# A change to a kernel

A Trainium2 kernel in raw Bass. Each change is traced through the code before it is run; then its result is given, and at the end why.

## The inputs

From the reference program:

~~~python
D_MODEL = 2048
BATCH = 1
SEQ = 256
DEPTH = 1
DEC_BATCH = 8
DEC_SEQ = 8
PAST_LEN = 2048
PAGE_SIZE = 128
MIX_WIDTH = D_MODEL
LRU_WIDTH = MIX_WIDTH // 2
LRU_HEADS = 8
LRU_BLOCK = LRU_WIDTH // LRU_HEADS
CONV_W = 4
LRU_C = 8.0
ATTN_WIDTH = MIX_WIDTH - LRU_WIDTH
HEAD_DIM = 128
N_HEADS = ATTN_WIDTH // HEAD_DIM
N_KV_HEADS = 2
GROUP = N_HEADS // N_KV_HEADS
WINDOW = 128
ROPE_THETA = 10000.0
D_FF = 5504
N_MOD = 9
EPS = 1e-6
NEG = -1e30
IN_SPLITS = (LRU_WIDTH, 2 * LRU_WIDTH, 2 * LRU_WIDTH + N_HEADS * HEAD_DIM,
             2 * LRU_WIDTH + (N_HEADS + N_KV_HEADS) * HEAD_DIM)
IN_COLS = 2 * LRU_WIDTH + (N_HEADS + 2 * N_KV_HEADS) * HEAD_DIM
kernel_name = 'hymba_rglru_swa_macaron_step'
_drawn_inputs = setup_inputs
def setup_inputs(seed: int = 0) -> dict:
    key = jax.random.key(seed)
    ks = iter(jax.random.split(key, 40))
    f32 = jnp.float32
    L = DEPTH
    def nrm(shape, scale):
        return jax.random.normal(next(ks), shape, f32) * scale
    u = jax.random.uniform(next(ks), (L, LRU_WIDTH), f32, 0.9, 0.999)
    return {
        'x_prompt': nrm((BATCH, SEQ, D_MODEL), 1.0),
        'x_sample': nrm((DEC_BATCH, DEC_SEQ, D_MODEL), 1.0),
        'c_prompt': nrm((BATCH, D_MODEL), 1.0),
        'c_sample': nrm((DEC_BATCH, D_MODEL), 1.0),
        'state_conv': nrm((L, DEC_BATCH, CONV_W - 1, LRU_WIDTH), 1.0),
        'state_lru': nrm((L, DEC_BATCH, LRU_WIDTH), 0.5),
        'cache_k_win': nrm((L, DEC_BATCH, WINDOW, N_KV_HEADS, HEAD_DIM), 1.0),
        'cache_v_win': nrm((L, DEC_BATCH, WINDOW, N_KV_HEADS, HEAD_DIM), 1.0),
        'ada_w': nrm((L, D_MODEL, N_MOD * D_MODEL), 0.5 * D_MODEL ** -0.5),
        'ada_b': nrm((L, N_MOD * D_MODEL), 0.02),
        'norm_ffn1': 1.0 + nrm((L, D_MODEL), 0.05),
        'norm_mix': 1.0 + nrm((L, D_MODEL), 0.05),
        'norm_ffn2': 1.0 + nrm((L, D_MODEL), 0.05),
        'ffn1_w_gate': nrm((L, D_MODEL, D_FF), D_MODEL ** -0.5),
        'ffn1_w_up': nrm((L, D_MODEL, D_FF), D_MODEL ** -0.5),
        'ffn1_w_down': nrm((L, D_FF, D_MODEL), D_FF ** -0.5),
        'w_in': nrm((L, D_MODEL, IN_COLS), D_MODEL ** -0.5),
        'conv_w': nrm((L, CONV_W, LRU_WIDTH), CONV_W ** -0.5),
        'conv_b': nrm((L, LRU_WIDTH), 0.02),
        'lru_w_a': nrm((L, LRU_HEADS, LRU_BLOCK, LRU_BLOCK), LRU_BLOCK ** -0.5),
        'lru_b_a': nrm((L, LRU_HEADS, LRU_BLOCK), 0.02),
        'lru_w_x': nrm((L, LRU_HEADS, LRU_BLOCK, LRU_BLOCK), LRU_BLOCK ** -0.5),
        'lru_b_x': nrm((L, LRU_HEADS, LRU_BLOCK), 0.02),
        'lru_lambda': jnp.log(u) - jnp.log1p(-u),
        'attn_sinks': nrm((L, N_HEADS), 1.0),
        'w_out': nrm((L, MIX_WIDTH, D_MODEL), MIX_WIDTH ** -0.5),
        'ffn2_w_gate': nrm((L, D_MODEL, D_FF), D_MODEL ** -0.5),
        'ffn2_w_up': nrm((L, D_MODEL, D_FF), D_MODEL ** -0.5),
        'ffn2_w_down': nrm((L, D_FF, D_MODEL), D_FF ** -0.5),
        'norm_final': 1.0 + nrm((D_MODEL,), 0.05),
    }
def setup_inputs(seed=0):
    import zlib
    import numpy as np
    out = dict(_drawn_inputs(seed))
    spreads = {}
    factors = {'norm_ffn1': 7.835, 'norm_ffn2': 7.506, 'lru_b_a': 8.0, 'lru_b_x': 8.0, 'attn_sinks': 8.0}
    for name, (base, spread) in spreads.items():
        noise = np.random.default_rng([zlib.crc32(name.encode()), seed]).standard_normal(out[name].shape)
        drawn = base * np.exp(spread * noise) if base else spread * noise
        out[name] = __import__('jax').numpy.asarray(drawn.astype(out[name].dtype))
    for name, factor in factors.items():
        out[name] = (out[name] * factor).astype(out[name].dtype)
    return out
~~~

## The kernel

This version passes the check below. Parts that the changes do not touch are left out, as marked.

~~~python
from contextlib import ExitStack
import concourse.bass as bass
from concourse import mybir
ALU = mybir.AluOpType
ACT = mybir.ActivationFunctionType
AX = mybir.AxisListType
F32 = mybir.dt.float32
F32R = mybir.dt.float32r
P = 128
D = 2048
KB = D // P
SEQ = 256
NB = 8
DS = 8
SAMP = NB * DS
T = SEQ + SAMP
NC_ = NB + 1
D_FF = 5504
FB = D_FF // P
CB = 8
# ... lines 21 to 26 left out
NKV = 2
# ... lines 28 to 35 left out
MODS = 8
SPLIT = 4
UNIT = 1024
# ... lines 39 to 61 left out
X_F2 = X_OUT + KB
H_BASE = (0, KB, 3 * KB)
Q = KB // 4
IN_TURN = ((0, 0), (0, 1), (1, 0), (1, 1))
SIDE_BY_SIDE = ((0, 0), (1, 0), (0, 1), (1, 1))
X_MOVES = 10
WARM_UP, WARM_HEAD = 22, 10
EARLY = (11, 13)
SUMMED = (None, 0, KB - 1, 2 * KB - 2)
SET_UP = 2
def mixer_plan():
    order = [(24 + kv, "k", kv, 0) for kv in range(NKV)] + [(26 + kv, "v", kv, 0) for kv in range(NKV)]
    for kv in range(NKV):
        order += [(16 + GRP * kv + h, "q", kv, h) for h in range(GRP)]
        for h in range(GRP):
            order += [(GRP * kv + h, "x", kv, h), (LH + GRP * kv + h, "y", kv, h)]
    groups, gates, freed, by = [], {}, [], {"V": G_MIX, "A": 0}
    for _, kind, kv, h in order:
        groups.append(G_MIX + len(freed))
        of_head = {"x": h - 1 if h else None, "y": h if h == GRP - 1 else None}.get(kind)
        if of_head is not None:
            gates[GRP * kv + of_head] = G_MIX + len(freed) + 1
        for _ in range(3 if of_head is not None else 1):
            who = "A" if kind in "xy" else "V"
            by[who] += 1
            freed.append((who, by[who]))
    return [o[0] for o in order], [o[1:] for o in order], groups, gates, freed
MIX_ORDER, MIX_KIND, MIX_GROUP, GATE_GROUP, MIX_FREED = mixer_plan()
def act_count(kind, head):
    if kind == "gates":
        return MIX_FREED[GATE_GROUP[head] + 1 - G_MIX][1]
    kv, h = divmod(head, GRP)
    return MIX_FREED[MIX_GROUP[MIX_KIND.index((kind, kv, h))] - G_MIX][1]
def tail_plan():
    order = [(0, 1, 2) if q % 2 == 0 else (1, 0, 2) for q in range(4)]
    places, by, done = {}, {"A": 0, "V": 0}, {}
    for q in range(4):
        for i, t in enumerate(order[q]):
            who = "A" if (3 * q + i) % 2 == 0 else "V"
            by[who] += 1
            done[q, t] = (who, by[who])
            places[q, t] = (4, 5, 6, 0, 1, 2, 3)[(3 * q + i) % 7]
    return order, places, done
Y_ORDER, Y_BANK, Y_DONE = tail_plan()
TOK_DMAS = 2 + 2 * NB
C_NORM, C_CW, C_CB, C_BA, C_BX, C_LAM, C_ADAB = 0, 64, 96, 104, 112, 120, 128
C_SCONV = C_ADAB + N_MOD * KB
C_SLRU = C_SCONV + NB * 3 * LH
N_PRM = C_SLRU + NB * LH
INS = ['x_prompt', 'x_sample', 'c_prompt', 'c_sample', 'cache_k_win', 'cache_v_win', 'ada_units',
# ... lines 112 to 118 stand in the diff
        ('k_sample', (1, NB, WIN, NKV, P)), ('v_sample', (1, NB, WIN, NKV, P))]
def build(nc, io):
    ctx = ExitStack()
    with ctx:
        def sb(name, shape, dt=F32):
            return ctx.enter_context(nc.sbuf_tensor(name, shape, dt))
        def sem(name):
            return ctx.enter_context(nc.semaphore(name))
        raw = sb("raw", [P, RAW, UNIT])
        mod_raw = sb("mod_raw", [P, MODS // 2, UNIT])
        hi = sb("hi", [P, SPLIT, UNIT], F32R)
        lo = sb("lo", [P, SPLIT, UNIT], F32R)
        x = sb("x", [P, KB, T])
        with nc.sbuf_tensor("h_hi", [P, KB, T], F32R) as h_hi, nc.sbuf_tensor("h_lo", [P, KB, T], F32R) as h_lo:
            pass
        h_free = sb("h_free", [P, 2 * KB * T])
        mod = sb("mod", [P, N_MOD * KB, NC_])
        prm = sb("prm", [P, N_PRM])
        ident = sb("ident", [P, P])
        ones = sb("ones", [P, P])[:, :]
        c_t = sb("c_t", [P, KB, 32])
        small = sb("small", [P, 96])
        with nc.sbuf_tensor("a_hi", [P, CB, T], F32R) as a_hi, nc.sbuf_tensor("a_lo", [P, CB, T], F32R) as a_lo:
            pass
        work = sb("work", [P, 18500])
        def carve(at, *shape):
            n = 1
            for s in shape:
                n *= s
            v = work[:, at:at + n]
            if len(shape) == 2:
                v = v.rearrange("p (a b) -> p a b", b=shape[1])
            if len(shape) == 3:
                v = v.rearrange("p (a b c) -> p a b c", b=shape[1], c=shape[2])
            return v, at + n
        at = 2 * CB * T
        silu_g, at = carve(at, 2, T)
        prod, at = carve(at, 2, T)
        xn, at = carve(at, 3, T)
        h_samp, at = carve(at, KB, SAMP)
        mod_row, at = carve(at, 256)
        rstd, at = carve(at, T)
        rms_t = rstd
        sum_sq, at = carve(at, T)
        diag, _ = carve(at, 3, P)
        sq, at = carve(at, 2, T)
        mod_raw_2, ffn_end = carve(at, MODS // 2, UNIT)
        part, _ = carve(0, 2, CB, T)
        prods = (prod, xn[:, 0:2, :], silu_g, prod)
        x_tok, _ = carve(0, 3, D)
        x_first = sq[:, 0:E, 0:SEQ]
        c_tok, _ = carve(3 * D, D)
        y_tok, _ = carve(0, 3, D)
# ... lines 172 to 174 left out
        ck_t, at = carve(at, NB, P)
        q_p, at = carve(at, GRP, SEQ)
        q_s, at = carve(at, NB, GRP, DS)
# ... lines 178 to 181 left out
        v_t, _ = carve(at, NKV, T)
        xb_p, at = carve(at, 3 + SEQ)
        xb_s, at = carve(at, NB, 3 + DS)
# ... lines 185 to 191 left out
        a_s, at = carve(at, NB, 1 + DS)
        u_p, at = carve(at, SEQ)
        u_s, at = carve(at, NB, 1 + DS)
        hs_p, at = carve(at, SEQ)
        hs_s, at = carve(at, NB, 1 + DS)
# ... lines 197 to 199 left out
        ck_tok, at = carve(at, NB, P)
        cv_tok, at = carve(at, NB, P)
# ... lines 202 to 206 left out
        mod_raw_3, _ = carve(early, MODS // 2, UNIT)
        st_rows = mod_raw_2[:, 0, 0:3 * P]
        mask_p = tables[:, 0:3 * P]
        mask_s = [tables[:, 3 * P + (P + SAMP) * b:3 * P + (P + SAMP) * (b + 1)] for b in range(2)]
# ... lines 211 to 273 left out
            sem, ("scored", "masked", "maxed", "exp_done", "probs_ready", "pt_turned", "pt_copied", "o_ready", "o_copied"))
        xc_ready, gates_ready, gate_acts, gel_z, gel_t, lru_done, state_saved = map(
            sem, ("xc_ready", "gates_ready", "gate_acts", "gel_z", "gel_t", "lru_done", "state_saved"))
        gelu_ready = sem("gelu_ready")
        early_hi = sem("early_hi")
        first_up = sem("first_up")
        xb_state = sem("xb_state")
        xg_ready, y_turned, y_copied, y_copied_2 = sem("xg_ready"), sem("y_turned"), sem("y_copied"), sem("y_copied_2")
        tok_ms, tok_part, tok_rms, tok_rstd = sem("tok_ms"), sem("tok_part"), sem("tok_rms"), sem("tok_rstd")
        st_turned, st_copied = sem("st_turned"), sem("st_copied")
        sp_ready, sp_exp = sem("sp_ready"), sem("sp_exp")
        act_chain, dve_chain, pool_chain = sem("act_chain"), sem("dve_chain"), sem("pool_chain")
        stored = sem("stored")
        cache_stored, state_stored = sem("cache_stored"), sem("state_stored")
        def plus(n, turns, per):
            return n if turns is None else turns * per + n
        def raw_slot(u):
            return raw[:, u % RAW, :]
        def mod_slot(n, group):
            if n < MODS // 2:
                return mod_raw[:, n, :]
            last = isinstance(group, int) and group == 34
            return (mod_raw_3 if last else mod_raw_2)[:, n - MODS // 2, :]
        def spare_slot(n, group):
            if group == 32:
                return h_free[:, n * UNIT:(n + 1) * UNIT]
            return work[:, n * UNIT:(n + 1) * UNIT] if n < 5 else beside_st[:, n - 5, :]
        def generation(group):
            return group - 1 if isinstance(group, int) and group > 32 else group
        def mod_count(group):
            return generation(group) * 16 + 16
        def hi_slot(u):
            return hi[:, u % SPLIT, :]
        def lo_slot(u):
            return lo[:, u % SPLIT, :]
        def bank(g):
            return acc[g % ACC]
        def sample(v):
            return v[:, SEQ:T].rearrange("p (b s) -> p b s", s=DS)
        def sample_part(n, k):
            if n == 0:
                return (k // E + 1, k + E) if k % E == 0 else None
            starts = (0, 1, Q, 2 * Q, 3 * Q)
            if k not in starts:
                return None
            i = starts.index(k)
            return PASSES + len(starts) * (n - 1) + i + 1, (starts + (KB,))[i + 1]
        def unit_floats(u):
            for first in (U_F1, U_F2):
                at = first + 4 * CH_U + TAIL * 4
                if at <= u < at + KB // 2:
# ... lines 325 to 334 stand in the diff
            def load(u, turns, name, unit, floats=UNIT):
                if u >= RAW or turns is not None:
                    sp.wait_ge(lo_done, plus(u - RAW + 1, turns, RAW))
                sp.dma_start(raw_slot(u)[:, 0:floats], io[name][bass.ds(unit * P, P), :]).then_inc(landed[u % RAW], 16)
            ada = io['ada_units']
            def mod_load(n, place, group):
                if isinstance(group, int) and group == 33:
                    sp.wait_ge(mod_used, 31 * MODS + n + 1)
                elif not isinstance(group, int) or group > 0:
                    sp.wait_ge(mod_used, group * MODS + (n + 1 - MODS))
                sp.dma_start(mod_slot(n, group), ada[bass.ds(place * (MODS * P) + n * P, P), :]).then_inc(mod_landed[n], 16)
            def spare_load(n, group):
                row = (group * MODS + n) * P
                sp.dma_start(spare_slot(n, group), ada[row:row + P, :]).then_inc(spare_landed[group == 35], 16)
            def ffn(u0, layer, with_mod):
                gate, up, down, down_tail = (f"ffn{layer}_{part}_units" for part in ("gate", "up", "down", "tail"))
                def up_pair(u, turns, block, group, ahead=1):
                    for n in range(8):
                        w, half = SIDE_BY_SIDE[n % 4]
                        load(u + n, turns, (gate, up)[w], block * 2 + 2 * (n // 4) + half)
                        if group is not None and 3 <= n < 7:
                            mod_load(n - 3, group + ahead, group + ahead)
                    if group is not None:
                        for n in range(4, MODS):
                            mod_load(n, group + ahead, group + ahead)
                def down_eight(u, turns, c, block, group):
                    for n in range(8):
                        load(u + n, turns, down, c * KB + block + n)
                        if group is not None and 3 <= n < 7:
                            mod_load(n - 3, group + 1, group + 1)
                    if group is not None:
                        for n in range(4, MODS):
                            mod_load(n, group + 1, group + 1)
                def chunk(u, turns, c, group, mod_up, mod_down):
                    with sp.Fori(0, 4) as i:
                        up_pair(u, turns + i * 2, c * CB + i * 2, group + i if mod_up else None)
                    u += CB * 4
                    with sp.Fori(0, 2) as i:
                        down_eight(u, turns + i * 2, c, i * CB, group + 4 + i if mod_down else None)
                def tail(u):
                    for s in range(TAIL):
                        for n in range(4):
                            load(u, None, (gate, up)[n // 2], (CHUNKS * CB + s) * 2 + n % 2)
                            u += 1
                    for n in range(KB // 2):
                        load(u, None, down_tail, n, TU)
                        u += 1
                    return u
                if with_mod:
                    with sp.Fori(1, 4) as c:
# ... lines 385 to 417 left out
            sp.dma_start(ident[:, :], io['identity']).then_inc(ident_in, 16)
            for t in range(2):
                sp.dma_start(x_tok[:, t, :], io['x_prompt'][0, t * P:(t + 1) * P, :]).then_inc(x_in[t], 16)
            sp.dma_start(x_tok[0:SAMP, 2, :], io['x_sample'].rearrange("b s n -> (b s) n")).then_inc(x_in[2], 16)
            head_group(0, range(MODS))
            for u in range(3):
                head_unit(u)
            head_group(1, range(MODS))
            for u in range(3, 7):
                head_unit(u)
            for e in range(1, PASSES):
                head_group(e + 1, range(6))
                head_unit(4 * e + 3)
                head_group(e + 1, range(6, MODS))
                for u in range(4 * e + 4, 4 * e + 7):
                    head_unit(u)
            for u in range(PASSES * 4 + 3, PASSES * 4 + KB):
                n = u - PASSES * 4
                head_unit(u)
                if n % 4 == 0:
                    head_group(8 + n // 4, range(MODS))
            head_group(12, range(MODS))
            ffn(U_F1, 1, True)
            for unit in range(8):
                load(U_MIX + unit, None, 'in_units', unit)
            for n in range(4, MIX_BLOCKS):
                for half in range(2):
                    load(U_MIX + 2 * n + half, None, 'in_units', 2 * n + half)
                if n == 6:
                    for part in range(MODS // 2):
                        mod_load(part, 34, 34)
                if n == 12:
                    sp.wait_ge(tok_ready, NKV)
                    sp.dma_start(io['v_prompt'][0, 0], tok[:, 1]).then_inc(tok_stored, 16)
                    sp.dma_start(io['k_prompt'][0, 0], tok[:, 3]).then_inc(tok_stored, 16)
                    for b in range(NB):
                        rows = slice(b * DS, (b + 1) * DS)
                        sp.dma_start(io['v_sample'][0, b, WIN - DS:], tok[rows, 2]).then_inc(tok_stored, 16)
                        sp.dma_start(io['k_sample'][0, b, WIN - DS:], tok[rows, 4]).then_inc(tok_stored, 16)
            for i in range(4):
                for unit in range(8 * i, 8 * (i + 1)):
                    load(U_OUT + unit, None, 'out_units', unit)
                if i == 2:
                    sp.wait_ge(masked, 12)
                    sp.wait_ge(o_ready, 12)
                    sp.wait_ge(gates_ready, LH)
                    for part in range(MODS // 2, MODS):
                        mod_load(part, 34, 34)
            sp.wait_ge(h_ready, 3 * KB)
            sp.wait_ge(state_saved, LH)
            for part in range(MODS):
                spare_load(part, 35)
            ffn(U_F2, 2, False)
            for q in range(4):
# ... lines 472 to 478 stand in the diff
            sp.wait_ge(stored, 12 * 16)
            sp.wait_ge(tok_stored, TOK_DMAS * 16)
            sp.wait_ge(cache_stored, 2 * 16)
            sp.wait_ge(state_stored, 5 * 16)
        @block.tensor
        def _(pe):
            mm = nc.tensor.matmul
            def turn(out, in_, n):
                return nc.tensor.transpose(out, in_, ident[0:n, 0:n])
            def arrive(u, turns):
                pe.wait_ge(lo_done, plus(u + 1, turns, RAW))
            def free_bank(g, gturns, freed_before=0):
                if g - ACC - freed_before >= 0 or gturns is not None:
                    pe.wait_ge(dve_freed, plus(g - ACC + 1 - freed_before, gturns, ACC))
            def products(out, u, j, cols, col, r_hi, r_lo, first, last):
                w_hi = hi_slot(u)[:, j * cols + col:j * cols + col + P]
                w_lo = lo_slot(u)[:, j * cols + col:j * cols + col + P]
                mm(out, w_hi, r_hi, start=first, stop=False)
                mm(out, w_hi, r_lo, start=False, stop=False)
                return mm(out, w_lo, r_hi, start=False, stop=last)
            def mod_unit(part, group):
                spare = isinstance(group, int) and group in (32, 35)
                if spare:
                    pe.wait_ge(spare_landed[group == 35], MODS * 16)
                else:
                    pe.wait_ge(mod_landed[part], mod_count(group))
                src = spare_slot(part, group) if spare else mod_slot(part, group)
                if part == 0 and not (isinstance(group, int) and group == 0):
                    pe.wait_ge(mod_row_ready, group)
                for j in range(2):
                    for h in range(2):
                        rows = slice(32 * (2 * j + h), 32 * (2 * j + h + 1))
                        last = mm(psum[rows, B_MOD, 0:256], c_t[:, 2 * part + j, :],
                                  src[:, j * 512 + h * 256:j * 512 + (h + 1) * 256], start=(part == 0), stop=(part == 7))
                last.then_inc(mod_used, 1)
            def mod_turn(group):
                pe.wait_ge(mod_row_ready, group + 1)
                if not isinstance(group, int) or group > 0:
                    pe.wait_ge(mod_done, group)
                for j in range(2):
                    last = turn(psum[:, B_MODT, j * P:(j + 1) * P], mod_row[:, j * P:(j + 1) * P], P)
                last.then_inc(mod_turned, 1)
            def warm_up(b, times):
                for _ in range(times):
                    mm(psum[:, b, 0:P], ones, ones, start=True, stop=True)
            pe.wait_ge(set_up, SET_UP)
            warm_up(B_NORM, WARM_UP)
            def turn_c():
                pe.wait_ge(c_silu, 1)
                for k in range(KB):
                    last = turn(psum[:, 5, NC_ * k:NC_ * (k + 1)], c_tok[0:NC_, k * P:(k + 1) * P], NC_)
                last.then_inc(c_turned, 1)
            def turn_x(t, b):
                per, width = (4, P) if t < 2 else (8, SAMP)
# ... lines 533 to 766 left out
            def token_major(kv):
# ... lines 768 to 776 left out
                turn(psum[0:SAMP, B_TOK, 3 * P:4 * P], v_t[:, kv, SEQ:T], P)
                turn(psum[0:SAMP, B_O, 0:P], k_t[:, kv, SEQ:T], P).then_inc(tok_turned, 1)
# ... lines 779 to 788 left out
            def scores(kv, t):
# ... lines 790 to 799 left out
                else:
# ... lines 801 to 804 left out
                    last = mm(out[:, P:P + SAMP], q_s[:, b0:b0 + 4, :, :].rearrange("p b g s -> p (b g s)"),
                              k_t[:, kv, SEQ:T], start=True, stop=True)
                last.then_inc(scored, 1)
            def turn_probs(kv, t):
# ... lines 809 to 818 left out
                else:
                    turn(out[:, 0:P], score[:, 0:P], P)
                    last = turn(out[0:SAMP, P:2 * P], score[:, P:P + SAMP], P)
                last.then_inc(pt_turned, 1)
            def values(kv, t):
# ... lines 824 to 834 left out
                else:
                    if t == GRP:
                        pe.wait_ge(cv_in, 16 * (kv + 1))
                    mm(out[:, 0:P], tok[0:SAMP, 2, kv, :], probs_t[0:SAMP, P:2 * P], start=True, stop=False)
# ... lines 839 to 908 left out
            def turn_y(q):
                for i, t in enumerate(Y_ORDER[q]):
                    n = 3 * q + i
                    rows = P if t < 2 else SAMP
# ... lines 913 to 917 left out
                    if n >= 7:
                        who, count = Y_DONE[(n - 7) // 3, Y_ORDER[(n - 7) // 3][(n - 7) % 3]]
                        pe.wait_ge(y_copied if who == "A" else y_copied_2, count)
# ... lines 921 to 925 left out
            def token_sums(src, b):
                for t in range(3):
                    rows = P if t < 2 else SAMP
# ... lines 929 to 939 left out
        def _(act):
# ... lines 941 to 954 left out
            act.dma_start(c_tok[0:1, :], io['c_prompt']).then_inc(c_in, 16)
            act.dma_start(c_tok[1:NC_, :], io['c_sample']).then_inc(c_in, 16)
# ... lines 957 to 965 left out
            def rms(n):
                act.wait_ge(ms_ready, n)
                run(rms_t, psum[:, B_NORM, 0:T], ACT.Sqrt, bias=eps, scale=1.0 / D).then_inc(rms_ready, 1)
# ... lines 969 to 994 left out
            run(rstd_tok, ms_tok, ACT.Sqrt, bias=eps, scale=1.0 / D).then_inc(first_rms, 1)
# ... lines 996 to 1142 left out
            def evacuate(n):
# ... lines 1144 to 1152 left out
                if kind == "x":
# ... lines 1154 to 1156 left out
                    run(xb_s[:, :, 3:3 + DS], sample(src), ACT.Copy).then_inc(act_freed, 1)
# ... lines 1158 to 1169 left out
            def gate_functions(kv, h):
# ... lines 1171 to 1174 left out
                chain(run(a_s[:, :, 1:1 + DS], sample(th_r), ACT.Exp, scale=m4, bias=m4))
# ... lines 1176 to 1184 left out
            def copy_probs(kv, t):
# ... lines 1186 to 1188 left out
                else:
                    run(probs_t[:, 0:P], psum[:, B_PT, 0:P], ACT.Copy)
                    run(probs_t[0:SAMP, P:2 * P], psum[0:SAMP, B_PT, P:2 * P], ACT.Copy).then_inc(pt_copied, 1)
            def copy_values(kv, t):
# ... lines 1193 to 1195 left out
                else:
                    for g in range(GRP):
                        src = psum[:, B_O, 0:P].rearrange("p (b g s) -> p g b s", g=GRP, s=DS)[:, g]
                        dst = mix[:, LH + GRP * kv + g, SEQ + 32 * (t - GRP):SEQ + 32 * (t - GRP + 1)]
                        last = run(dst.rearrange("p (b s) -> p b s", s=DS), src, ACT.Copy)
                    last.then_inc(o_copied, 1)
            def exponents(kv, t):
# ... lines 1203 to 1208 left out
                else:
                    run(score[:, 0:P + SAMP], score[:, 0:P + SAMP], ACT.Exp, bias=neg_top[:, 0:1], accum_out=den[:, 0:1])
# ... lines 1211 to 1262 left out
                if kind == "y" and h == GRP - 1:
                    gate_tanhs(kv, h)
                    if not last:
                        gate_functions(kv, h)
            early_operand()
            for n in range(2):
                finished(U_OUT + n)
                split(U_OUT + n + SPLIT)
            gate_functions(NKV - 1, GRP - 1)
            finished(U_OUT + 2)
            split(U_OUT + 2 + SPLIT)
            act.wait_ge(lru_done, LH)
            run(h_hi[:, KB - 1, :], mix[:, LH - 1, :], ACT.Copy).then_inc(h_hi_ready, LH)
            act.wait_ge(tok_stored, TOK_DMAS * 16)
            for n in range(3, 8):
                finished(U_OUT + n)
                split(U_OUT + n + SPLIT)
                if n >= 4:
                    square(n - 4, 2, x_done, X_OUT + n - 3)
            with act.Fori(1, 4) as i:
                for n in range(8):
                    finished(U_OUT + n, i * 2)
                    split(U_OUT + n + SPLIT, i * 2)
                    if n >= 4:
                        m = n - 4
                        act.wait_ge(x_done, i * 4 + X_OUT + m + 1)
                        act.wait_ge(summed, i * 4 + SUMMED[2] + m - 1)
                        run(sq[:, m % 2, :], x[:, bass.ds(i * 4 + m, 1), :].rearrange("p a n -> p (a n)"),
                            ACT.Square).then_inc(squared, 1)
                        if m == 2:
                            root_table()
            rms(2)
            copy_group(34)
            modulate(2, 6, 0, KB, U_F2)
            copy_group(35)
            act.wait_ge(st_turned, 1)
            run(st_rows[:, 0:2 * P], psum[:, B_PT, 0:2 * P], ACT.Copy)
            run(st_rows[0:32, 2 * P:3 * P], psum[0:32, B_PT, 2 * P:3 * P], ACT.Copy).then_inc(st_copied, 1)
            ffn(U_F2, G_F2, X_F2, 3, False)
            act.wait_ge(tok_part, 2)
            act.wait_ge(tok_ms, 2)
            for t in range(3):
                rows = P if t < 2 else SAMP
                last = run(rstd_tok[0:rows, t:t + 1], psum[0:rows, B_LAST, t:t + 1], ACT.Sqrt, bias=ms_tok[0:rows, t:t + 1],
                           scale=1.0 / D)
            last.then_inc(tok_rms, 1)
            act.wait_ge(tok_rstd, 1)
            for q in range(4):
                for i, t in enumerate(Y_ORDER[q]):
                    if Y_DONE[q, t][0] == "A":
                        act.wait_ge(y_turned, 3 * q + i + 1)
# ... lines 1314 to 1320 stand in the diff
        def _(dve):
            v = nc.vector
            chained = [0]
            def chain(instruction):
                chained[0] += 1
                instruction.then_inc(dve_chain, 1)
                dve.wait_ge(dve_chain, chained[0])
            def split(u, turns=None):
                n = unit_floats(u)
                dve.wait_ge(hi_done, plus(u + 1, turns, RAW))
                v.tensor_tensor(lo_slot(u)[:, 0:n], raw_slot(u)[:, 0:n], hi_slot(u)[:, 0:n],
                                ALU.subtract).then_inc(lo_done, 1)
            def finished(u, turns=None):
                dve.wait_ge(unit_done, plus(u + 1, turns, RAW))
            def add_mod(group):
                at = mod[:, bass.ds(group * 4, 4), :].rearrange("p (h c) n -> p h c n", c=2)
                bias = prm[:, bass.ds(group * 4 + C_ADAB, 4)].rearrange("p (h c) -> p h c", c=2)
                add_sums(group, at, bias)
            def add_pairs(group):
                blk = slice(E * group, E * (group + 1))
                at = mod[:, 0:2 * KB, :].rearrange("p (h k) n -> p h k n", h=2)[:, :, blk, :]
                bias = prm[:, C_ADAB:C_ADAB + 2 * KB].rearrange("p (h k) -> p h k", h=2)[:, :, blk]
                add_sums(group, at, bias)
            def add_sums(group, at, bias):
                src = psum[:, B_MODT, 0:2 * P].rearrange("p (c j h n) -> p j h c n", c=2, j=2, h=2)[:, :, :, :, 0:NC_]
                bias = bias.unsqueeze(3).broadcast_to((P, 2, 2, NC_))
                dve.wait_ge(mod_turned, group + 1)
                v.tensor_tensor(at, src[:, 0], bias, ALU.add).then_inc(mod_half, 1)
                dve.wait_ge(mod_half, group + 1)
                v.tensor_tensor(at, at, src[:, 1], ALU.add).then_inc(mod_done, 1)
            v.memset(x_tok[SAMP:P, 2, :], 0.0).then_inc(blank, 1)
            v.memset(c_t[:, :, NC_:32], 0.0)
            def copy_c():
                dve.wait_ge(c_turned, 1)
                src = psum[:, 5, 0:NC_ * KB].rearrange("p (k c) -> p k c", c=NC_)
                v.tensor_copy(c_t[:, :, 0:NC_], src).then_inc(c_ready, 1)
            def scale(n, vector, k0, blocks, groups):
                at = mod[:, KB * vector + k0:KB * vector + k0 + blocks, :]
                w = prm[:, C_NORM + KB * n + k0:C_NORM + KB * n + k0 + blocks].unsqueeze(2).broadcast_to((P, blocks, NC_))
                dve.wait_ge(mod_done, groups)
                v.scalar_tensor_tensor(out=at, in0=at, scalar=1.0, in1=w, op0=ALU.add, op1=ALU.mult).then_inc(scale_ready, 1)
            def normed(n, sc, k):
                dve.wait_ge(rstd_ready, n + 1)
                dve.wait_ge(scale_ready, k // E + 1 if n == 0 else PASSES + n)
                if k >= 3:
                    dve.wait_ge(h_ready, H_BASE[n] + k - 2)
                v.scalar_tensor_tensor(out=xn[:, k % 3, 0:SEQ], in0=x[:, k, 0:SEQ], scalar=mod[:, KB * sc + k, 0:1],
                                       in1=rstd[:, 0:SEQ], op0=ALU.mult, op1=ALU.mult).then_inc(xn_ready, 1)
            def lo_part(n, sh, k):
                part = sample_part(n, k)
                if part is not None:
# ... lines 1372 to 1379 left out
            def samples(n, sh, k):
# ... lines 1381 to 1383 left out
                out = part_q.rearrange("p k (b s) -> p k b s", s=DS)
                dve.wait_ge(samp_scaled, (n - 1) * 4 + k // Q + 1)
                chain(v.tensor_tensor(part_q, part_q, rstd[:, SEQ:T].unsqueeze(1).broadcast_to((P, blocks, SAMP)), ALU.mult))
                v.tensor_tensor(out, out, mod[:, KB * sh + k:KB * sh + end_k, 1:NC_].unsqueeze(3).broadcast_to((P, blocks, NB, DS)),
# ... lines 1388 to 1428 left out
            def move_x(t, b):
                per, width = (4, P) if t < 2 else (8, SAMP)
# ... lines 1431 to 1448 left out
            v.tensor_tensor(h_samp[:, 0:E, :], x[:, 0:E, SEQ:T], rstd[:, SEQ:T].unsqueeze(1).broadcast_to((P, E, SAMP)),
# ... lines 1450 to 1471 left out
            def take_pair(e, i, pair):
# ... lines 1473 to 1475 left out
                blk = slice(i // 2 * 4 + 2 * pair, i // 2 * 4 + 2 * pair + 2)
# ... lines 1477 to 1486 left out
            def multiply_pair(n):
                blk = slice(2 * n, 2 * n + 2)
# ... lines 1489 to 1491 left out
            def rest_of_pair(n):
                blk = slice(2 * n, 2 * n + 2)
# ... lines 1494 to 1536 left out
            def update(m, g, vector, before):
# ... lines 1538 to 1542 left out
                v.tensor_tensor(sample(prod[:, g % 2, :]), sample(src), gate[:, 1:NC_].unsqueeze(2).broadcast_to((P, NB, DS)),
# ... lines 1544 to 1667 left out
            conv_state = prm[:, C_SCONV:C_SCONV + NB * 3 * LH].rearrange("p (b j k) -> p b j k", j=3, k=LH)
            new_conv_s = st[:, 0:192].rearrange("p (b j k) -> p b j k", j=3, k=LH)
            new_conv_p = st[:, 256:280].rearrange("p (j k) -> p j k", k=LH)
            def first_tap(head):
# ... lines 1672 to 1679 left out
                v.tensor_copy(new_conv_s[:, :, :, head], xb_s[:, :, DS:DS + 3])
                v.tensor_copy(new_conv_p[:, :, head], xb_p[:, SEQ:SEQ + 3])
                v.tensor_scalar(xc[:, 0:SEQ], xb_p[:, 0:SEQ], w[0], b, ALU.mult, ALU.add)
                chain(v.tensor_scalar(sample(xc), xb_s[:, :, 0:DS], w[0], b, ALU.mult, ALU.add))
            def other_taps(head):
                xc = xc2[:, head % 2, :]
                w = [prm[:, C_CW + j * LH + head:C_CW + j * LH + head + 1] for j in range(CONV)]
                for j in range(1, CONV):
                    v.scalar_tensor_tensor(out=xc[:, 0:SEQ], in0=xb_p[:, j:j + SEQ], scalar=w[j], in1=xc[:, 0:SEQ],
                                           op0=ALU.mult, op1=ALU.add)
                    last = v.scalar_tensor_tensor(out=sample(xc), in0=xb_s[:, :, j:j + DS], scalar=w[j], in1=sample(xc),
# ... lines 1691 to 1694 left out
            def recurrence(head):
                dve.wait_ge(gate_acts, head + 1)
                v.scalar_tensor_tensor(out=root[:, 0:SEQ], in0=a_p, scalar=1.0, in1=root[:, 0:SEQ], op0=ALU.add, op1=ALU.mult)
                chain(v.scalar_tensor_tensor(out=sample(root), in0=a_s[:, :, 1:1 + DS], scalar=1.0, in1=sample(root),
# ... lines 1699 to 1703 left out
                v.tensor_copy(u_s[:, :, 0], prm[:, C_SLRU:C_SLRU + NB * LH].rearrange("p (b k) -> p b k", k=LH)[:, :, head])
                chain(v.tensor_tensor(u_s[:, :, 1:1 + DS], sample(root), sample(xc), ALU.mult))
# ... lines 1706 to 1713 left out
                v.scalar_tensor_tensor(out=sample(mix[:, head, :]), in0=sample(gel), scalar=0.5, in1=hs_s[:, :, 1:1 + DS],
                                       op0=ALU.mult, op1=ALU.mult).then_inc(lru_done, 1)
            def copy_tokens(kv):
# ... lines 1717 to 1721 left out
                v.tensor_copy(tok[0:SAMP, 2, kv, :], src[0:SAMP, 3 * P:4 * P])
                v.tensor_copy(tok[0:SAMP, 4, kv, :], psum[0:SAMP, B_O, 0:P]).then_inc(tok_ready, 1)
            def softmax_head(kv, t):
                job = 6 * kv + t
                dve.wait_ge(scored, job + 1)
                n, mask = (3 * P, mask_p) if t < GRP else (P + SAMP, mask_s[t - GRP])
# ... lines 1728 to 1739 left out
            def softmax_tail(kv, t):
# ... lines 1741 to 1748 left out
                else:
                    v.tensor_scalar(score[:, 0:P + SAMP], score[:, 0:P + SAMP], den[:, 0:1], None,
# ... lines 1751 to 1830 left out
            v.tensor_scalar(ms_tok[:, 0:2], psum[:, B_NORM, 0:2], 1.0 / D, EPS, ALU.mult, ALU.add).then_inc(tok_part, 1)
            v.tensor_scalar(ms_tok[0:SAMP, 2:3], psum[0:SAMP, B_NORM, 2:3], 1.0 / D, EPS, ALU.mult, ALU.add).then_inc(tok_part, 1)
            dve.wait_ge(tok_rms, 1)
            v.reciprocal(rstd_tok[:, 0:2], rstd_tok[:, 0:2])
            v.reciprocal(rstd_tok[0:SAMP, 2:3], rstd_tok[0:SAMP, 2:3]).then_inc(tok_rstd, 1)
            dve.wait_ge(tok_rstd, 1)
            for q in range(4):
                for i, t in enumerate(Y_ORDER[q]):
                    if Y_DONE[q, t][0] == "V":
                        dve.wait_ge(y_turned, 3 * q + i + 1)
                        rows = P if t < 2 else SAMP
# ... lines 1842 to 1844 left out
        def _(pool):
# ... lines 1846 to 1853 left out
            pool.dma_start(prm[:, :], io['params']).then_inc(prm_in, 16)
            def load_cached_keys(kv):
                src = io['cache_k_win'][0, :, :, kv, :].rearrange("b s d -> s b d")
                pool.dma_start(ck_tok, src).then_inc(ck_in, 16)
            def load_cached_values(kv):
                src = io['cache_v_win'][0, :, :, kv, :].rearrange("b s d -> s b d")
                pool.dma_start(cv_tok, src).then_inc(cv_in, 16)
            def load_gates(kv):
                heads = slice(GRP * kv, GRP * (kv + 1))
                pool.dma_start(w_a, io['lru_w_a'][0, heads].rearrange("h i j -> i h j")).then_inc(gates_in, 16)
                pool.dma_start(w_x, io['lru_w_x'][0, heads].rearrange("h i j -> i h j")).then_inc(gates_in, 16)
# ... lines 1865 to 1876 left out
            def vec(at, k):
                return mod[:, KB * at + k:KB * at + k + Q, 1:NC_].unsqueeze(3).broadcast_to((P, Q, NB, DS))
            def scaled_samples(sc, q):
                k = q * Q
                out = h_samp[:, k:k + Q, :].rearrange("p k (b s) -> p k b s", s=DS)
                return g.tensor_tensor(out, x[:, k:k + Q, SEQ:T].rearrange("p k (b s) -> p k b s", s=DS), vec(sc, k), ALU.mult)
            def scale_samples():
                pool.wait_ge(rstd_ready, 1)
                pool.wait_ge(x_moved, X_MOVES)
                g.tensor_tensor(h_samp[:, E:KB, :], x[:, E:KB, SEQ:T],
                                rstd[:, SEQ:T].unsqueeze(1).broadcast_to((P, KB - E, SAMP)), ALU.mult).then_inc(all_scaled, 1)
                pool.wait_ge(all_scaled, 1)
                pool.wait_ge(prm_in, 16)
            def samples(sc, sh):
                for e in range(PASSES):
                    pool.wait_ge(scale_ready, e + 1)
                    k = e * E
                    out = h_samp[:, k:k + E, :].rearrange("p k (b s) -> p k b s", s=DS)
                    vectors = [mod[:, KB * at + k:KB * at + k + E, 1:NC_].unsqueeze(3).broadcast_to((P, E, NB, DS))
# ... lines 1896 to 1911 left out
            pool.dma_start(sinks, io['attn_sinks'].broadcast_to((P, NH))).then_inc(sinks_in, 16)
            pool.dma_start(tables, io['tables']).then_inc(tables_in, 16)
# ... lines 1914 to 1919 left out
            for n, (new, old) in enumerate((('k_sample', 'cache_k_win'), ('v_sample', 'cache_v_win'))):
                pool.wait_ge(mod_used, (22 + 2 * n) * MODS)
                pool.dma_start(io[new][0, :, 0:WIN - DS].rearrange("b s h d -> b (s h d)"),
                               io[old][0, :, DS:WIN].rearrange("b s h d -> b (s h d)")).then_inc(cache_stored, 16)
            squares_and_samples(1, 4)
            conv_state = prm[:, C_SCONV:C_SCONV + NB * 3 * LH].rearrange("p (b j k) -> p b j k", j=3, k=LH)
# ... lines 1926 to 1935 left out
            def save_state(head):
                pool.wait_ge(lru_done, head + 1)
                g.tensor_copy(new_lru_s[:, :, head], hs_s[:, :, DS])
# ... lines 1939 to 1961 left out
            conv_rows = io['conv_sample'][0].rearrange("b j (k n) -> (b j k) n", n=P)
            pool.dma_start(conv_rows[0:P], st_rows[:, 0:P]).then_inc(state_stored, 16)
            pool.dma_start(conv_rows[P:192], st_rows[0:64, P:2 * P]).then_inc(state_stored, 16)
            pool.dma_start(io['lru_sample'][0].rearrange("b (k n) -> (b k) n", n=P), st_rows[64:P, P:2 * P]).then_inc(state_stored, 16)
            pool.dma_start(io['conv_prompt'][0, 0].rearrange("j (k n) -> (j k) n", n=P), st_rows[0:24, 2 * P:3 * P]).then_inc(state_stored, 16)
            pool.dma_start(io['lru_prompt'][0].rearrange("a (k n) -> (a k) n", n=P), st_rows[24:32, 2 * P:3 * P]).then_inc(state_stored, 16)
            add_squares(3, KB - 1)
def shape_constants(np):
    i, j = np.arange(P)[:, None], np.arange(2 * P)[None, :]
    never = np.float32(-1e30)
    t = np.zeros((P, 6 * P + 4 + 2 * T), np.float32)
    t[:, 0:P] = np.where(j[:, :P] <= i, 0, never)
    t[:, P:3 * P] = np.where((j <= P + i) & (j >= i), 0, never)
    step, seq = i % DS, i // (GRP * DS)
    new = np.arange(SAMP)[None, :]
    for half in range(2):
        m = t[:, 3 * P + (P + SAMP) * half:3 * P + (P + SAMP) * (half + 1)]
        m[:, 0:P] = np.where(j[:, :P] >= step, 0, never)
        m[:, P:] = np.where((new // DS == 4 * half + seq) & (new % DS <= step), 0, never)
    t[:, 6 * P:6 * P + 4] = (i // DS % GRP == np.arange(GRP)[None, :])
    pos = np.concatenate([np.arange(SEQ), np.tile(PAST + np.arange(DS), NB)]).astype(np.float32)
    inv = (np.float32(10000.0) ** (-np.arange(64, dtype=np.float32) / np.float32(64))).astype(np.float32)
    ang = inv[:, None] * pos[None, :]
    c, s = np.cos(ang), np.sin(ang)
    t[:, 6 * P + 4:6 * P + 4 + T] = np.concatenate([c, c])
    t[:, 6 * P + 4 + T:] = np.concatenate([-s, s])
    return {'identity': np.eye(P, dtype=np.float32), 'tables': t}
def weight_units(np, inputs):
    def units(pieces):
        return np.concatenate([p.reshape(P, -1) for p in pieces])
    def cut(w, k0, k1, c0, c1):
        return w.reshape(-1, P, w.shape[1])[k0:k1, :, c0:c1].transpose(1, 0, 2)
    def halves(w, block):
        return [cut(w, h * HB, (h + 1) * HB, block * P, (block + 1) * P) for h in range(2)]
    def quarters(w, block):
        return [cut(w, q * Q, (q + 1) * Q, block * P, (block + 2) * P) for q in range(QUARTERS)]
    w = {name: np.asarray(inputs[name])[0] for name in ('ada_w', 'ffn1_w_gate', 'ffn1_w_up', 'ffn1_w_down', 'w_in', 'w_out',
                                                        'ffn2_w_gate', 'ffn2_w_up', 'ffn2_w_down')}
    pairs = w['ada_w'][:, 0:2 * D].reshape(D, 2, PASSES, E * P).transpose(0, 2, 1, 3).reshape(D, 2 * D)
    ada = np.concatenate([pairs, w['ada_w'][:, 2 * D:]], axis=1)
    laid = {'ada_units': ada.reshape(MODS, 2, P, -1, 512).transpose(3, 0, 2, 1, 4).reshape(-1, UNIT)}
    for layer in (1, 2):
        for part in ('gate', 'up'):
            m = w[f'ffn{layer}_w_{part}']
            if layer == 1:
                first, begin = [cut(m, e * E, (e + 1) * E, i * 4 * P, (i + 1) * 4 * P) for e in range(PASSES) for i in range(2)], CB
            else:
                first, begin = quarters(m, 0), 2
            laid[f'ffn{layer}_{part}_units'] = units(first + [u for block in range(begin, FB) for u in halves(m, block)])
        m = w[f'ffn{layer}_w_down']
        laid[f'ffn{layer}_down_units'] = units([cut(m, c * CB, (c + 1) * CB, n * P, (n + 1) * P)
                                                for c in range(CHUNKS) for n in range(KB)])
        laid[f'ffn{layer}_tail_units'] = units([cut(m, CHUNKS * CB, FB, 2 * n * P, 2 * (n + 1) * P) for n in range(KB // 2)])
    first = [u for both in zip(*(quarters(w['w_in'], MIX_ORDER[2 * i]) for i in range(2))) for u in both]
    laid['in_units'] = units(first + [u for block in MIX_ORDER[4:] for u in halves(w['w_in'], block)])
    laid['out_units'] = units([halves(w['w_out'], 4 * i + m)[1 - half] for i in range(4) for half in range(2) for m in range(4)])
    return laid
def parameters(np, inputs):
    order = ('norm_ffn1', 'norm_mix', 'norm_ffn2', 'norm_final', 'conv_w', 'conv_b', 'lru_b_a', 'lru_b_x', 'lru_lambda',
             'ada_b', 'state_conv', 'state_lru')
    return {'params': np.concatenate([np.asarray(inputs[name]).reshape(-1, P).T for name in order], axis=1)}
def kernel(**inputs):
    import numpy as np
    import concourse.bacc as bacc
    from concourse.bass_utils import run_bass_kernel_spmd
    nc = bacc.Bacc("TRN2", target_bir_lowering=False, num_devices=1)
    data = {**inputs, **weight_units(np, inputs), **parameters(np, inputs), **shape_constants(np)}
    arrays, io = {}, {}
    for name in INS:
        a = np.ascontiguousarray(data[name])
        arrays[f"in_{name}"] = a
        io[name] = nc.dram_tensor(f"in_{name}", a.shape, mybir.dt.from_np(a.dtype), kind="ExternalInput").ap()
    for name, shape in OUTS:
# ... lines 2035 to 2038 stand in the diff
~~~

## The check

Each version is built for the chip and then run in the instruction-level simulator with its race detector on. The run must end, and the outputs must be finite and agree with the reference within bounds. A version can fail by a data race, a semaphore race, a deadlock, NaN or inf, wrong values, a read of memory that it has not written, or a refusal by the build. The simulator fills memory that was never written with NaN and refuses most reads of bytes that still belong to an earlier tile.

## Change 1, to the kernel above

~~~diff
--- before.py
+++ after.py
@@ -112,7 +112,7 @@
        'ffn1_gate_units', 'ffn1_up_units', 'ffn1_down_units', 'ffn1_tail_units', 'in_units', 'lru_w_a',
        'lru_w_x', 'attn_sinks', 'out_units', 'ffn2_gate_units', 'ffn2_up_units', 'ffn2_down_units',
        'ffn2_tail_units', 'params', 'identity', 'tables']
-OUTS = [('y_prompt', (1, SEQ, D)), ('y_sample', (NB, DS, D)),
+OUTS = [('y_prompt_units', (4 * SEQ, 4 * P)), ('y_sample_units', (4 * SAMP, 4 * P)),
         ('conv_prompt', (1, 1, 3, LRU)), ('lru_prompt', (1, 1, LRU)),
         ('k_prompt', (1, 1, WIN, NKV, P)), ('v_prompt', (1, 1, WIN, NKV, P)),
         ('conv_sample', (1, NB, 3, LRU)), ('lru_sample', (1, NB, LRU)),
@@ -325,10 +325,10 @@
                     return TU
             return UNIT
         def y_rows(q, t):
-            cols = slice(4 * q * P, 4 * (q + 1) * P)
             if t < 2:
-                return io['y_prompt'][0, t * P:(t + 1) * P, cols]
-            return io['y_sample'].rearrange("b s n -> (b s) n")[:, cols]
+                row = (2 * q + t) * P
+                return io['y_prompt_units'][row:row + P, :]
+            return io['y_sample_units'][q * SAMP:(q + 1) * SAMP, :]
         block = ctx.enter_context(nc.Block())
         @block.sync
         def _(sp):
@@ -472,7 +472,7 @@
                 cols = slice(4 * q * P, 4 * (q + 1) * P)
                 for t in Y_ORDER[q]:
                     who, count = Y_DONE[q, t]
-                    if q == 3 and who == "A":
+                    if q >= 2 and who == "A":
                         continue
                     sp.wait_ge(y_copied if who == "A" else y_copied_2, count)
                     sp.dma_start(y_rows(q, t), y_tok[0:P if t < 2 else SAMP, t, cols]).then_inc(stored, 16)
@@ -1314,7 +1314,7 @@
                         rows = P if t < 2 else SAMP
                         run(y_tok[0:rows, t, 4 * q * P:4 * (q + 1) * P], psum[0:rows, Y_BANK[q, t], :], ACT.Copy,
                             scale=rstd_tok[0:rows, t:t + 1]).then_inc(y_copied, 1)
-                        if q == 3:
+                        if q >= 2:
                             act.wait_ge(y_copied, Y_DONE[q, t][1])
                             act.dma_start(y_rows(q, t), y_tok[0:rows, t, 4 * q * P:4 * (q + 1) * P]).then_inc(stored, 16)
         @block.vector
@@ -2035,4 +2035,7 @@
         io[name] = nc.dram_tensor(f"out_{name}", shape, F32, kind="ExternalOutput").ap()
     build(nc, io)
     r = run_bass_kernel_spmd(nc, [arrays], core_ids=[0])
-    return tuple(r.results[0][f"out_{name}"] for name, _ in OUTS)
+    out = {name: np.asarray(r.results[0][f"out_{name}"]) for name, _ in OUTS}
+    out['y_prompt_units'] = out['y_prompt_units'].reshape(4, SEQ, 4 * P).transpose(1, 0, 2).reshape(1, SEQ, D)
+    out['y_sample_units'] = out['y_sample_units'].reshape(4, SAMP, 4 * P).transpose(1, 0, 2).reshape(NB, DS, D)
+    return tuple(out[name] for name, _ in OUTS)
~~~

### Trace

1. The hunks, in order.
 - `OUTS`: `y_prompt` becomes `y_prompt_units`, shape (4*SEQ, 4*P) = (1024, 512). `y_sample` becomes `y_sample_units`, shape (4*SAMP, 4*P) = (256, 512).
 - `y_rows`: the destination is now a block of rows instead of a block of columns. It touches the DRAM side of the twelve stores.
 - Sync loop: stores owned by "A" are skipped for `q >= 2` instead of `q == 3`. It touches `y_copied`, `y_copied_2` and `stored`.
 - Scalar engine loop: its own wait on `y_copied` and its own store run for `q >= 2`. It touches `y_tok`, `y_copied` and `stored`.
 - `kernel`: the two outputs are reshaped on the host before being returned.

2. `tail_plan` by hand. Even q has order (0, 1, 2), odd q has (1, 0, 2), and n = 3q + i is "A" when even.
 - q=0: t0 A1, t1 V1, t2 A2.
 - q=1: t1 V2, t0 A3, t2 V3.
 - q=2: t0 A4, t1 V4, t2 A5.
 - q=3: t1 V5, t0 A6, t2 V6.
 There are six copies on each engine.

3. Is each (q, t) stored exactly once? Sync skips `q >= 2 and who == "A"`, which is (2,0), (2,2) and (3,0). It issues three stores for q=0, three for q=1, one for q=2 (t1) and two for q=3 (t1, t2), which is 9. The scalar engine enters its branch only under `Y_DONE[q, t][0] == "A"`, and `if q >= 2` selects (2,0), (2,2), (3,0), which is 3. The sum is 12, and `sp.wait_ge(stored, 12 * 16)` asks for 192 = 12 × 16. The two conditions are exact complements, so no store is doubled and none is lost.

4. Can `stored` be met by the wrong increments? It is raised from the sync queue and the scalar queue, which finish in no fixed order relative to each other. The printed lines have one wait on it, for the full 192. The Trainium skill's page "DMA: Bandwidth & Descriptors" warns that a partial count on a shared semaphore does not say which transfer landed; here the value waited for is the total of all increments, so it cannot be reached until every one has landed. Neither queue has a wait at an intermediate value.

5. Do the newly moved stores read finished bytes? At (2,0) the scalar engine writes `y_tok[0:128, 0, 1024:1536]` with `.then_inc(y_copied, 1)`, its fourth such increment. Then `act.wait_ge(y_copied, Y_DONE[q, t][1])` waits for 4, and only then is the DMA issued. At (2,2) the rows are 64, the columns are again 1024:1536 in plane 2, and the wait is for 5. At (3,0) the wait is for 6. The increment is attached to the ACTIVATE itself, and the printed code raises `y_copied` only there, so a value of 4 needs copies 1 to 4. The ordering comes from the semaphore, not from program order on the queue.

6. Can a later copy overwrite bytes still being read by a store? The copy for (3,0) writes columns 1536:2048 of plane 0, while the store of (2,0) reads 1024:1536 of it. Copy (2,2) writes plane 2. Each (q, t) has its own 512 columns of `y_tok`, so no slot is reused. The vector copies go to (2,1), (3,1) and (3,2), which are disjoint from these too.

7. Could the added waits on the scalar queue close a cycle? After copy n=6, the wait for 4 depends on that copy only. After n=8 the wait for 5 is met the same way, and after n=10 the wait for 6. No printed wait of PE or the vector engine in the tail depends on `stored`. PE at n >= 7 waits for the copy of n-7: n=7 needs A1, n=8 needs V1, n=9 needs A2, n=10 needs V2, n=11 needs A3. All precede the first added store at n=6. The hidden lines of `turn_y` are not changed. Sync no longer waits for A4 or A5; its q=2 wait is `y_copied_2` at 4, then 5 and 6, which the vector engine reaches independently.

8. Do the removed sync waits for A4 and A5 protect anything else? On sync the waits that left are exactly those of (2,0) and (2,2), and their stores left with them. The stores after them, (2,1), (3,1) and (3,2), read vector-written bytes and carry waits on `y_copied_2`. The end of the kernel still requires all 192, which covers the scalar queue's transfers.

9. Are the destination slices in bounds, disjoint and complete? For t < 2, `row = (2 * q + t) * P`: (0,0) gives 0, (0,1) gives 128, (1,0) gives 256, (2,0) gives 512, (3,1) gives 896 with end 1024. The eight blocks tile 1024 rows. For samples, q*64 to (q+1)*64 gives 0:64 up to 192:256. Source `y_tok[0:P, t, cols]` is [128, 512] against [128, 512], and the sample case is [64, 512] against [64, 512]. Fp32 goes to fp32, so no cast is asked of the hardware queues, and both destinations are plain DRAM rows.

10. Does the host layout restore the values? Prompt: reshape (4, 256, 512) puts row 256q + 128t + p at [q, 128t+p]. `transpose(1, 0, 2)` gives [token, q, column], and the reshape to (1, 256, 2048) puts column c of quarter q at 512q + c, matching `cols = slice(4 * q * P, ...)`. Sample: (4, 64, 512) to (64, 4, 512) to (8, 8, 2048), with row b*8+s as token, matching the old "(b s)" flattening.

11. Are the names consistent? `io[name]` is created from `OUTS` and `out_{name}` is read back with the same names. `np` is imported in `kernel`, and `SEQ`, `SAMP`, `P`, `NB`, `DS`, `D` are defined at module level. The tuple follows `OUTS`, with y prompt and y sample still first. The printed code uses the old names only in `y_rows`, which is rewritten. Left-out lines cannot be inspected for another use; none is indicated by the diff. `y_rows` is defined in `build` before all engine blocks and no longer uses `cols`; the sync loop keeps its own `cols` for the source.

12. Weighing. No count, slot, shape or layout came out wrong. The riskiest new access is the scalar-queue store of (2,0) reading columns its own engine has just written; `act.wait_ge(y_copied, Y_DONE[q, t][1])` with value 4 closes it. The final `stored` total of 192 still matches 9 + 3 stores. The version is expected to run to the end with matching outputs.

Verdict before the run: it passes the check (chance of passing: 96 in 100).

### Result

The version passed the check.

## Why change 1 passed

A near version failed with a data race:

~~~text
RaceCondition: Single-core race (core 0)
WRITE(out_y_prompt_units) without proper synchronization with prior op WRITE(out_y_prompt_units) that updates stored to 96, but this WRITE only waited on stored >= 0. Both are SDMA packets (numbered per (queue, engine) ring, over the whole run, in the order their producers registered them): prior is packets on HWDGE queue of Activation (qActDynamicHW) engines 0,1,2,3,4,5,6,7,8,9,10,11,12,13,14,15 (#2 on engine 0); current is packets on HWDGE queue of SP (qSPDynamicHW) engines 0,1,2,3,4,5,6,7,8,9,10,11,12,13,14,15 (#924 on engine 0): different DMA queues, and nothing but a waited semaphore orde [cut]
[cut]
~~~

From that version to this one:

~~~diff
--- before.py
+++ after.py
@@ -473,5 +473,5 @@
                 for t in Y_ORDER[q]:
                     who, count = Y_DONE[q, t]
-                    if q == 3 and who == "A":
+                    if q >= 2 and who == "A":
                         continue
                     sp.wait_ge(y_copied if who == "A" else y_copied_2, count)
~~~

The place that could break most easily is the split of the twelve output stores between two queues. The scalar engine issues a store where its `Y_DONE[q, t][0] == "A"` branch meets `q >= 2`: (2,0), (2,2) and (3,0). Sync must skip exactly those, and `if q >= 2 and who == "A": continue` does so. Sync issues 9 stores and the scalar queue 3, so `sp.wait_ge(stored, 12 * 16)` asks for exactly the total.

The near version had `q == 3` on the sync side, so (2,0) and (2,2) were stored by both queues. The message fits: two WRITEs to `out_y_prompt_units`, the prior on the Activation queue, the current on the SP queue, with `stored` waited only at 0. The pair is likely (2,0), the only prompt block stored twice; the message does not name it. By the printed code that version also raises `stored` by 14 × 16 = 224 against a wait for 192, so the final wait could pass early (not run).

The deciding rule is in the message and in the Trainium skill's "DMA: Bandwidth & Descriptors": nothing but a waited semaphore orders DMAs of different queues. Here each output block has one writer, so no such order is needed.

On a chip. No chip run of this version is shown, and a pass in the simulator leaves that open.

The trace in hindsight. The forecast was right. Step 3 decided it: it listed the stores of both queues, 9 and 3, and found the two conditions to be complements, which is the line that the near version lacked. Step 5 closed the other risk: the waits on `y_copied` for 4, 5 and 6 before the stores of (2,0), (2,2) and (3,0). Steps 7 and 11 touched left-out lines (`turn_y`, other uses of the old names); the pass settles, in the simulator, the doubt about names.

To carry over. When stores are moved from one issuing queue to another, list the stores that each side issues and check that the skip on one is exactly the condition for storing on the other, and that the final semaphore wait equals the total of the increments of all stores.
